# A change to a kernel

A Trainium2 kernel in Tile. Each change is traced through the code before it is run; then its result is given, and at the end why.

## The inputs

From the reference program:

~~~python
D_MODEL = 1024
BATCH = 1
SEQ = 256
DEPTH = 2
N_A_LAYERS = DEPTH // 2
N_B_LAYERS = DEPTH - N_A_LAYERS
HEAD_DIM = 64
SB_HEADS = D_MODEL // HEAD_DIM
NSA_HEADS = D_MODEL // HEAD_DIM
NSA_KV_HEADS = 4
NSA_GROUP = NSA_HEADS // NSA_KV_HEADS
N_BRANCHES = 3
ROPE_DIMS = HEAD_DIM // 4
ROPE_THETA = 500000.0
D_FF = -(-8 * D_MODEL // (3 * 256)) * 256
Q_BLOCK = 128
SEL_Q_BLOCK = 64
CMP_BLOCK = 32
CMP_STRIDE = 16
CMP_HIDDEN = 4 * HEAD_DIM
SEL_BLOCK = 64
N_SEL = 8
N_LOCAL_SEL = 2
WINDOW = 512
EPS = 1e-6
NEG = -1e30
FORCE = 1e4
kernel_name = 'hybrid_stickbreak_nsa_yoco'
_drawn_inputs = setup_inputs
def setup_inputs(seed: int = 0) -> dict:
    key = jax.random.key(seed)
    ks = jax.random.split(key, 22)
    f32 = jnp.float32
    def dense(k, shape):
        return jax.random.normal(k, shape, f32) * shape[-2] ** -0.5
    def gain(k, shape):
        return 1.0 + 0.02 * jax.random.normal(k, shape, f32)
    H, G, Dh = NSA_HEADS, NSA_KV_HEADS, HEAD_DIM
    return {
        'x': jax.random.normal(ks[0], (BATCH, SEQ, D_MODEL), f32),
        'ffn1_norm': gain(ks[1], (DEPTH, D_MODEL)),
        'ffn1_w_in': dense(ks[2], (DEPTH, D_MODEL, 2 * D_FF)),
        'ffn1_w_out': dense(ks[3], (DEPTH, D_FF, D_MODEL)),
        'mix_norm': gain(ks[4], (DEPTH, D_MODEL)),
        'ffn2_norm': gain(ks[5], (DEPTH, D_MODEL)),
        'ffn2_w_in': dense(ks[6], (DEPTH, D_MODEL, 2 * D_FF)),
        'ffn2_w_out': dense(ks[7], (DEPTH, D_FF, D_MODEL)),
        'sb_w_qkv': dense(ks[8], (N_A_LAYERS, D_MODEL, 3 * SB_HEADS * Dh)),
        'sb_w_out': dense(ks[9], (N_A_LAYERS, SB_HEADS * Dh, D_MODEL)),
        'kv_norm': gain(ks[10], (D_MODEL,)),
        'nsa_w_kv': dense(ks[11], (D_MODEL, 2 * N_BRANCHES * G * Dh)),
        'nsa_k_norm': gain(ks[12], (N_BRANCHES, Dh)),
        'cmp_pos_k': 0.1 * jax.random.normal(ks[13], (CMP_BLOCK, Dh), f32),
        'cmp_pos_v': 0.1 * jax.random.normal(ks[14], (CMP_BLOCK, Dh), f32),
        'cmp_k_w1': dense(ks[15], (CMP_BLOCK * Dh, CMP_HIDDEN)),
        'cmp_k_w2': dense(ks[16], (CMP_HIDDEN, Dh)),
        'cmp_v_w1': dense(ks[17], (CMP_BLOCK * Dh, CMP_HIDDEN)),
        'cmp_v_w2': dense(ks[18], (CMP_HIDDEN, Dh)),
        'nsa_w_in': dense(ks[19], (N_B_LAYERS, D_MODEL, H * Dh + N_BRANCHES * H)),
        'nsa_q_norm': gain(ks[20], (N_B_LAYERS, Dh)),
        'nsa_w_out': dense(ks[21], (N_B_LAYERS, H * Dh, D_MODEL)),
    }
def setup_inputs(seed=0):
    import zlib
    import numpy as np
    out = dict(_drawn_inputs(seed))
    spreads = {}
    factors = {'ffn1_norm': 4.698,
     'mix_norm': 4.026,
     'ffn2_norm': 5.656,
     'kv_norm': 8.0,
     'nsa_k_norm': 8.0,
     'cmp_pos_k': 8.0,
     'cmp_pos_v': 23.049,
     'nsa_q_norm': 8.0}
    for name, (base, spread) in spreads.items():
        noise = np.random.default_rng([zlib.crc32(name.encode()), seed]).standard_normal(out[name].shape)
        drawn = base * np.exp(spread * noise) if base else spread * noise
        out[name] = __import__('jax').numpy.asarray(drawn.astype(out[name].dtype))
    for name, factor in factors.items():
        out[name] = (out[name] * factor).astype(out[name].dtype)
    return out
~~~

## The kernel

This version passes the check below. Parts that the changes do not touch are left out, as marked.

~~~python
from contextlib import ExitStack
import numpy as np
import concourse.bass as bass
import concourse.tile as tile
from concourse import mybir
F32 = mybir.dt.float32
R = mybir.dt.float32r
BF = mybir.dt.bfloat16
AF = mybir.ActivationFunctionType
OP = mybir.AluOpType
AX = mybir.AxisListType
PSUM = bass.MemoryType.PSUM
P = 128
S = 256
# ... lines 15 to 22 stand in the diff
G = 4
DH = 64
NC_ = 15
EPS = 1e-6
NEG = -1e30
# ... lines 28 to 37 left out
V_G = 0
# ... lines 39 to 42 left out
V_N = V_PV + 40
Q_BLOCKS = [[0, 1], [2, 3, 4], [5, 6, 7]]
Q_COLS = [304, 384, 384]
def _head(p, hh):
    return (2 * (p // 4) + hh) * 4 + p % 4
class Pair:
# ... lines 49 to 62 stand in the diff
        self.loads, self.need, self.order = [], [], {}
        seen = {}
        for u, x in enumerate(units):
            if isinstance(x, tuple):
                pair, form, q = x
                if pair not in seen:
                    seen[pair] = len(self.loads)
                    self.loads += [(pair, b, y) for b in range(4) for y in range(2)]
                y = 1 if form in ("12s", "22s") else q
                self.need.append(seen[pair] + 2 * Pair.NEEDS[form] + y + 1)
            else:
                self.order[u] = len(self.order)
                self.loads.append(u)
                self.need.append(len(self.loads))
        self.rank = sorted(self.order, key=self.order.get)
    def raw_tile(self, u):
        if u not in self.raw:
            self.raw[u] = self.pool.tile([P, 1024], F32, tag="wraw", bufs=self.raws, name=f"wraw{u}")
        return self.raw[u]
    def load_part(self, j, parts, u):
        src = self.units[u]
        n = src.shape[-1]
        sl = slice(j * n // parts, (j + 1) * n // parts)
        self.nc.sync.dma_start(self.raw_tile(u)[:, sl], src[:, sl])
    def load(self):
        if self.nl >= len(self.loads):
            return False
        x = self.loads[self.nl]
        if isinstance(x, tuple):
            pair, b, q = x
# ... lines 93 to 99 stand in the diff
            if i >= self.raws and self.rank[i - self.raws] >= self.ns:
                return False
            self.load_part(0, 1, x)
        self.nl += 1
        return True
    def ahead(self, n):
        u = min(self.ns + n, len(self.units) - 1)
        while self.nl < self.need[u]:
            if not self.load():
                return
    def split_part(self, u, j, parts):
        if u not in self.hi:
            self.hi[u] = self.pool.tile([P, 1024], R, tag="wh", bufs=self.bufs, name=f"wh{u}")
            self.lo[u] = self.pool.tile([P, 1024], R, tag="wl", bufs=self.bufs, name=f"wl{u}")
        sl = slice(j * 1024 // parts, (j + 1) * 1024 // parts)
        raw = self.raw.pop(u) if j == parts - 1 else self.raw[u]
        self.nc.scalar.activation(self.hi[u][:, sl], raw[:, sl], AF.Copy)
        self.nc.vector.tensor_tensor(self.lo[u][:, sl], raw[:, sl], self.hi[u][:, sl].bitcast(F32), op=OP.subtract)
        self.ns += j == parts - 1
    def form(self, pair, form, q):
        nc, raw = self.nc, pair.raw
        if form == "12s" and q == 0:
            nc.vector.tensor_tensor(raw[0], raw[0], raw[1], op=OP.add)
        if form == "22s" and q == 0:
            nc.vector.tensor_tensor(raw[0], raw[0], raw[3], op=OP.add)
            nc.gpsimd.dma_start(raw[1], raw[3], accum_op=OP.add)
        return raw[Pair.BASE[form]][:, q * 1024:(q + 1) * 1024]
    def pump(self, slack=1, low=LOW):
        u = self.ns
        if u >= (self.limit if slack else len(self.units)) or u >= self.nd + self.bufs - slack:
            return False
        self.ahead(0)
        if self.nl < self.need[u]:
            return False
        nc = self.nc
        x = self.units[u]
        hi = self.hi[u] = self.pool.tile([P, 1024], R, tag="wh", bufs=self.bufs, name=f"wh{u}")
        lo = self.lo[u] = self.pool.tile([P, 1024], R, tag="wl", bufs=self.bufs, name=f"wl{u}")
        prio = self.tc.cur_priority
        self.tc.cur_priority = prio + low
        if isinstance(x, tuple):
            n, raw = 1024, self.form(*x)
# ... lines 142 to 149 stand in the diff
        self.ns += 1
        self.ahead(AHEAD)
        return True
    def done(self, n=1):
        self.nd += n
    def take(self):
        u = self.nt
        while self.ns < u + 1:
            assert self.pump(0)
# ... lines 159 to 168 stand in the diff
PAIRS = {k: len({x[0] for x in v if x[0] in "ABCD"}) for k, v in PLANS.items()}
PRODUCT = {"1": "11", "5": "12s", "2": "21", "6": "22s", "3": "22", "7": "12t", "4": "21s"}
def build(tc, ctx, a, out):
    nc = tc.nc
    pr = ctx.enter_context(tc.tile_pool(name="pr", bufs=1, side="right"))
    pr.tile([P, 40], F32, name="padr")
    cp = ctx.enter_context(tc.tile_pool(name="cp", bufs=1))
    wp = ctx.enter_context(tc.tile_pool(name="wp", bufs=1, side="right"))
    rp = ctx.enter_context(tc.tile_pool(name="rp", bufs=1))
# ... lines 178 to 182 left out
    def accs(name):
        return [acc(f"{name}{i}") for i in range(2)]
    def zbank(name):
        return ps.tile([P, 512], F32, tag="z", bufs=2, name=name)
# ... lines 187 to 189 left out
        nc.tensor.matmul(o, xh, wh, start=start, stop=False, skip_group_check=True)
        nc.tensor.matmul(o, xh, wl, start=False, stop=False, skip_group_check=True)
        nc.tensor.matmul(o, xl, wh, start=False, stop=stop, skip_group_check=True)
    units = []
    def add(name, n=None):
        w = a[name]
        units.extend(w[i] for i in range(w.shape[0] if n is None else n))
# ... lines 197 to 204 stand in the diff
                units.extend(blk[4 * int(j) + i] for i in n)
            elif x[0] == "c":
                units.extend(out_[2 * int(x[1:]) + i] for i in range(2))
# ... lines 208 to 214 stand in the diff
    add_ffn(1, 0)
    for i in range(2):
        units.extend(a["sbv"][j] for j in range(4 * i, 4 * i + 4))
        units.extend(a["sbqk"][j] for j in range(8 * i, 8 * i + 8))
# ... lines 219 to 238 stand in the diff
    cst = cp.tile([P, C_N], F32, name="cst")
    w2 = cp.tile([P, 2, 2, DH], F32, name="w2")
    nc.scalar.dma_start(vec[:, 0:V_KN], a["vec"][:, 0:V_KN])
    for k in range(4):
        if k < 3:
            nc.sync.dma_start(xT[:, k:k + 1 + k // 2, :], a["xT"][:, k:k + 1 + k // 2, :])
        for u in range(2):
            W.load_part(k % 2, 2, u + 2 * (k // 2))
    W.nl = 4
    nc.sync.dma_start(xT[:, 4:8, :], a["xT"][:, 4:8, :])
    W.load()
    wz = rp.tile([P, P], BF, tag="sqs", bufs=1, name="wz")
# ... lines 251 to 259 left out
    negU = cp.tile([P, P], R, name="negU")
    negO = cp.tile([P, P], R, name="negO")
    msb = cp.tile([P, P], BF, name="msb")
    mns = cp.tile([P, 320], BF, name="mns")[:, 0:288]
    def consts():
        msk = rp.tile([P, 2, S], F32, tag="hg", bufs=4, name="msk").rearrange("p a b -> p (a b)")
# ... lines 266 to 274 left out
    def square(t, hf):
        if hf == 0:
            ssq[t] = rp.tile([P, 16], F32, tag="ssq", bufs=4, name="ssq")
        sc = rp.tile([P, 512], BF, tag="sqs", bufs=1, name="sqs")
# ... lines 279 to 288 left out
    def split_h(src, t, hf, gi, dst):
        hg = rp.tile([P, 4, P], F32, tag="hg", bufs=4, name="hg")
        dst.parts[t, hf] = hg
        c0 = V_G + gi * 8 + hf * 4
        nc.vector.tensor_tensor(hg, src, vec[:, c0:c0 + 4].unsqueeze(2).to_broadcast([P, 4, P]), op=OP.mult)
        hi = dst[0][:, hf * 4:hf * 4 + 4, t * P:(t + 1) * P]
        lo = dst[1][:, hf * 4:hf * 4 + 4, t * P:(t + 1) * P]
        nc.scalar.activation(hi, hg, AF.Copy)
        nc.vector.tensor_tensor(lo, hg, hi.bitcast(F32), op=OP.subtract)
# ... lines 298 to 307 left out
    class HT:
        def __init__(self, name):
            self.name, self.t, self.parts = name, None, {}
        def __getitem__(self, i):
            if self.t is None:
                self.t = rp.tile([P, 2, 8, S], R, tag="hT", bufs=2, name=f"hT_{self.name}")
            return self.t[:, i]
    def tail(mm, o, fac, targets):
        rs = [None, None]
        for hf in range(2):
# ... lines 318 to 330 left out
        if targets:
            square(1, 0)
            tsplit(0, 1, targets)
# ... lines 334 to 336 left out
        if not targets:
# ... lines 338 to 341 left out
        rs[1] = rstd(1)
        return rs, [lambda: tsplit(1, 0, targets), lambda: tsplit(1, 1, targets)]
    def proj_block(n, hT, first, post, o):
        w = {}
        def piece(i, u2, t):
            if post:
                post.pop(0)()
            for u in (2 * u2, 2 * u2 + 1):
                if u not in w:
                    w[u] = W.take()
                wh, wl = w[u]
                for c in range(2):
                    k = u * 2 + c
                    mm3(o[t], hT[0][:, k, t * P:(t + 1) * P], hT[1][:, k, t * P:(t + 1) * P],
                        wh[:, c * n:(c + 1) * n], wl[:, c * n:(c + 1) * n], k == 0, k == 7)
                if t == 1:
                    W.done()
                W.pump()
        order = [(u, t) for t in range(2) for u in range(2)] if first and post else [(u, t) for u in range(2) for t in range(2)]
        return [lambda i=i, u=u, t=t: piece(i, u, t) for i, (u, t) in enumerate(order)]
    def token_diag(rs):
        d = rp.tile([P, 256], F32, tag="sqs", bufs=1, name="diag")
        for t in range(2):
            nc.vector.tensor_scalar(d[:, t * P:(t + 1) * P], ident, rs[t][:, 2:3], None, op0=OP.mult)
        return d
    def token_row(d, dst):
        p = aux("rB")
        nc.tensor.matmul(p[:, 0:256], negO.bitcast(F32), d, start=True, stop=True)
        nc.scalar.activation(dst[:, 0:256], p[:, 0:256], AF.Copy, scale=0.125)
# ... lines 371 to 395 stand in the diff
            def gtrans(j):
                p = aux("gTp")
                for c in range(2):
                    for t in range(2):
                        nc.tensor.transpose(p[:, c * 256 + t * P:c * 256 + (t + 1) * P],
                                            gs[j, t][:, c * P:(c + 1) * P], ident)
                pv = p.rearrange("p (c t) -> p c t", c=2)
                gp, c0 = part(j)
                hi, lo = gp[0][:, c0:c0 + 2, :], gp[1][:, c0:c0 + 2, :]
                nc.scalar.activation(hi, pv, AF.Copy)
                nc.vector.tensor_tensor(lo, pv, hi.bitcast(F32), op=OP.subtract)
            def twin():
                o = [accs("a"), [zbank(f"b{i}") for i in range(2)]]
                ws = []
                for u in range(4):
                    for j in range(2):
                        wh, wl = W.take()
                        ws.append((wh, wl))
                    for c in range(2):
                        k = 2 * u + c
                        for j in range(2):
                            wh, wl = [x[:, c * 512:(c + 1) * 512] for x in ws[j]]
                            for i, (x, w) in enumerate(((hT[0], wh), (hT[1], wh), (hT[0], wl))):
# ... lines 419 to 422 left out
                    W.done(2)
                    for _ in range(2):
                        W.pump()
                start()
# ... lines 427 to 453 stand in the diff
                    v.tensor_tensor(xf[1][:, i], d[i], xf[0][:, i].bitcast(F32), op=OP.subtract)
                return xf
            B, SN = {}, {}
            def product(x, m):
                i = "ABCD".index(x)
                j0 = NB - 2 * PAIRS[l] + 2 * i
                if m == 1:
                    B["a"], B["c"] = zbank("pa"), zbank("pc")
# ... lines 462 to 464 left out
                k0, t = {1: (0, 0), 2: (4, 0), 4: (4, 1)}.get(m, (0, 0))
                f = {5: 0, 6: 1, 7: 2, 3: 3}.get(m)
                for q in range(2):
                    wh, wl = W.take()
                    for c in range(2):
                        k = 2 * q + c
                        if f is None:
                            xh, xl = [hT[y][:, k0 + k, t * P:(t + 1) * P] for y in range(2)]
                        else:
                            xh, xl = [y[:, f, k, :] for y in forms[0]]
                        mm3(o, xh, xl, wh[:, c * 512:(c + 1) * 512], wl[:, c * 512:(c + 1) * 512],
                            k == 0 and m in (1, 2, 5), k == 3 and m in (2, 3, 4))
# ... lines 477 to 489 stand in the diff
                    nc.vector.tensor_tensor(SN[0], o, SN[0], op=OP.add)
                    nc.scalar.activation(SN[0], SN[0], AF.Silu, scale=rs[0][:, 0:1])
                elif m == 3:
                    nc.vector.tensor_tensor(SN[1], o, SN[1], op=OP.add)
                    gated(0, SN[1], SN[0])
                elif m == 7:
                    nc.vector.tensor_tensor(SN[2], o, SN[2], op=OP.add)
                else:
                    nc.scalar.activation(sn(3), o, AF.Silu, scale=rs[1][:, 0:1])
                    gated(1, SN[2], SN[3])
            live = {}
            def step(x):
                if x[0] == "b":
# ... lines 503 to 509 stand in the diff
                        pc.pop(0)()
                        if len(pc) < 2:
# ... lines 512 to 517 stand in the diff
                    if not oo:
                        oo.extend([accs("o0"), accs("o1")])
                    chunk(2 * int(x[1:]))
                    chunk(2 * int(x[1:]) + 1)
                else:
                    product(x[0], int(x[1]))
            forms, oo, ws = [], [], {}
            def mm(k, t, hf, o=None):
# ... lines 526 to 528 left out
                gp, c0 = part(k // 2)
                c = c0 + k % 2
                mm3(oo[t][hf], gp[0][:, c, t * P:(t + 1) * P], gp[1][:, c, t * P:(t + 1) * P],
                    wh[:, hf * 512:hf * 512 + 512], wl[:, hf * 512:hf * 512 + 512], k == 0, k == 2 * NB - 1)
            def chunk(k):
                for t in range(2):
                    for hf in range(2):
# ... lines 536 to 560 stand in the diff
                ws[k] = W.take()
            if not targets:
                fin = [oo[1][1][:, 0:256], zbank("fin")[:, 0:256]]
                sl = slice(768, 1024)
                nc.vector.scalar_tensor_tensor(h[:, 1, sl], oo[1][1][:, 256:512], half[1], h[:, 1, sl], op0=OP.mult,
                                               op1=OP.add)
            def last(t, hf):
                if not targets and t == 1 and hf == 1:
                    for i, x in enumerate(fin):
                        for k in range(n, n + 4):
                            gp, c0 = part(k // 2)
                            c = c0 + k % 2
# ... lines 573 to 576 left out
                        nc.vector.scalar_tensor_tensor(h[:, 1, sl], x, half[1], h[:, 1, sl], op0=OP.mult, op1=OP.add)
# ... lines 578 to 583 left out
            return tail(last, oo, half, targets)
    def stick(hT, rs, post, targets):
        tc.keep_in_program_order(nc.scalar.preload_act_table_set("natural_log_exp_and_others"))
        with tc.tile_pool(name="sb", bufs=1) as sp:
            oT = [sp.tile([P, 8, S], R, name="oTh"), sp.tile([P, 8, S], R, name="oTl")]
            vp = [[sp.tile([P, 2, 4, 192], R, name=f"vp{i}{x}") for x in "hl"] for i in range(2)]
# ... lines 590 to 594 left out
            def v_evac(i, o):
                for t in range(2):
                    for hh in range(2):
                        hi, lo = [x[:, t, :, hh * 128:hh * 128 + 64] for x in vp[i]]
                        src = o[t].rearrange("p (q b d) -> p q b d", q=4, b=2)[:, :, hh, :]
                        nc.scalar.activation(hi, src, AF.Copy, scale=rs[t][:, 0:1])
                        nc.vector.scalar_tensor_tensor(lo, src, rs[t][:, 0:1], hi.bitcast(F32), op0=OP.mult,
# ... lines 602 to 621 left out
            def evac(p, o):
# ... lines 623 to 625 left out
                for hh in range(2):
                    r, r2 = slice(hh * 64, hh * 64 + 64), slice(64 - hh * 64, 128 - hh * 64)
                    x = sp.tile([P, 768], R, tag=f"qkT{hh}", bufs=2, name="qkT")
                    hi = x[r, 256:768]
# ... lines 630 to 723 left out
            oo = [accs("o0"), accs("o1")]
            ws = []
            def mm(k, t, hf):
                while len(ws) <= k:
                    ws.append(W.take())
                wh, wl = ws[k]
                c = hf * 512
                mm3(oo[t][hf], oT[0][:, k, t * P:(t + 1) * P], oT[1][:, k, t * P:(t + 1) * P],
                    wh[:, c:c + 512], wl[:, c:c + 512], k == 0, k == 7)
            def chunk(k):
                for t in range(2):
                    for hf in range(2):
                        mm(k, t, hf)
                W.done()
                W.pump()
            sums(6)
            chunk(0)
            chunk(1)
            values(6)
            scores(7)
            chunk(2)
            chunk(3)
# ... lines 746 to 758 left out
            return tail(last, oo, [1.0, 1.0], targets)
    def kv_phase(hT, rs, post, st):
        kp = st["pool"]
        kD = st["kD"] = [kp.tile([P, G, 544], R, name=f"kD{x}") for x in "hl"]
# ... lines 763 to 773 stand in the diff
        sm = rp
        for x in range(2):
            nc.gpsimd.memset(V[x][:, :, :, :, 64:128].bitcast(F32), 0.0)
        prev = None
        def evac(b, o):
            for t in range(2):
                r = rs[t][:, 0:1]
                if b == 0:
                    nc.scalar.activation(KC[:, t, :], o[t], AF.Copy, scale=r)
                    continue
                nc.scalar.activation(KR[:, t, b - 1, :], o[t][:, 0:256], AF.Copy, scale=r)
                for ag in range(2):
                    src = o[t][:, 256 + ag * P:256 + (ag + 1) * P].rearrange("p (b d) -> p b d", d=64)
                    vv = V[0][:, ag, b - 1, t, :].rearrange("p (b d) -> p b d", d=64)[:, 0:3:2, :]
                    ll = V[1][:, ag, b - 1, t, :].rearrange("p (b d) -> p b d", d=64)[:, 0:3:2, :]
                    nc.scalar.activation(vv, src, AF.Copy, scale=r)
                    nc.vector.scalar_tensor_tensor(ll, src, r, vv.bitcast(F32), op0=OP.mult, op1=OP.subtract)
        for b in range(3):
            o = accs("kv")
            for i, f in enumerate(proj_block(512, hT, b == 0, post, o)):
                f()
                if b > 0 and i % 2 == 0:
                    tsplit(b - 1, i // 2, st["late"])
# ... lines 797 to 799 left out
        st["evac_last"] = lambda: evac(2, prev)
        X = {}
        def k_norm():
            sq = ksq
            kf = ta[:, 1024:2048]
            nc.gpsimd.tensor_tensor(sq, kf, kf, op=OP.mult)
            s = sm.tile([P, 16], F32, tag="kss", bufs=1, name="kss")[:, 0:16]
            nc.vector.tensor_reduce(s, sq.rearrange("p (n d) -> p n d", d=DH), axis=AX.X, op=OP.add)
            nc.vector.tensor_scalar(s, s, 1.0 / DH, EPS, op0=OP.mult, op1=OP.add)
            r = sm.tile([P, 16], F32, tag="ksr", bufs=1, name="ksr")[:, 0:16]
            nc.gpsimd.tensor_tensor(r, s, mhalf, op=OP.pow)
            X["r"] = r
        def k_scale():
            kv = KR.rearrange("p t b (g d) -> p (t b g) d", d=DH)
            nc.gpsimd.tensor_tensor(kv, kv, X["r"].unsqueeze(2).to_broadcast([P, 16, DH]), op=OP.mult)
            for t in range(2):
                for b in range(2):
                    g = vec[:, V_KN + DH * (b + 1):V_KN + DH * (b + 2)]
                    v = KR[:, t, b, :].rearrange("p (g d) -> p g d", d=DH)
                    nc.gpsimd.tensor_tensor(v, v, g.unsqueeze(1).to_broadcast([P, G, DH]), op=OP.mult)
# ... lines 820 to 823 left out
        def k_trans(ag):
# ... lines 825 to 829 left out
            for hh in range(2):
                src = p[hh * 64:hh * 64 + 64, :].rearrange("p (t c) -> p t c", t=2)
                kv = [[x[d * 64:d * 64 + 64, 2 * ag + hh, :].rearrange("p (t c) -> p t c", t=2)[:, :, 0:256]
                       for d in range(2)] for x in kD]
                for d in range(2):
                    nc.scalar.activation(kv[0][d], src, AF.Copy)
                for d in range(2):
                    nc.vector.tensor_tensor(kv[1][d], src, kv[0][hh].bitcast(F32), op=OP.subtract)
        def c_trans(i, gp):
            p = aux("xtp")
            src = KC[:, :, i * 256 + gp * P:i * 256 + (gp + 1) * P].rearrange("p t (g d) -> p t g d", d=DH)
            for r in range(2):
                nc.vector.tensor_copy(dup[:, :, :, r, :], src)
            for g in range(2):
                for t in range(2):
                    nc.tensor.transpose(p[:, g * 256 + t * P:g * 256 + (t + 1) * P],
                                        dup[:, t, g, :, :].rearrange("p r d -> p (r d)"), ident)
            pv = p.rearrange("p (g s) -> p g s", g=2)
            nc.scalar.activation(xt[0:64, 2 * gp:2 * gp + 2, :], pv[0:64], AF.Copy)
# ... lines 849 to 855 stand in the diff
                for g in range(G):
                    src = xt[:, g, ch * 16:ch * 16 + 240].rearrange("p (i c two) -> p c i two", c=8, two=2)[:, :, :, 0]
                    pos = vec[:, v0 + ch * 8:v0 + ch * 8 + 8].unsqueeze(2).to_broadcast([P, 8, 15])
                    nc.gpsimd.tensor_tensor(xb[:, ch * 8:ch * 8 + 8, g, 0:15], src, pos, op=OP.add)
            xv = tb[:, 1024:2048].rearrange("p (c m) -> p c m", c=16)
            hi, lo = [X["xb"][i].rearrange("p a (b c) -> p (a b) c", c=P)[:, :, y * 64:y * 64 + 64] for y in range(2)]
            nc.scalar.activation(hi, xv, AF.Copy)
            nc.vector.tensor_tensor(lo, xv, hi.bitcast(F32), op=OP.subtract)
        def c_hidden(q):
            if q == 0:
                X["o"] = aux("hid")
            o = X["o"]
            xb_ = [X["xb"][i].rearrange("p a b -> p (a b)") for i in range(2)]
            for u in range(2 * q, 2 * q + 2):
# ... lines 870 to 876 left out
                        nc.tensor.matmul(oi, x, wh[:, w0:w0 + 256], start=k == 0 and i == 0, stop=False,
                                         skip_group_check=True)
                        nc.tensor.matmul(oi, x, wl[:, w0:w0 + 256], start=False, stop=k == 15, skip_group_check=True)
                W.done()
# ... lines 881 to 887 stand in the diff
        def c_out():
            p = aux("hidT")
            for k in range(2):
# ... lines 891 to 897 stand in the diff
            o = aux("co")
            for i in range(2):
                for k in range(2):
                    nc.tensor.matmul(o[0:64, i * 64:i * 64 + 64], hT_[:, k, i * 64:i * 64 + 64], w2[:, i, k, :],
                                     start=(k == 0), stop=(k == 1))
            co = fp.tile([64, 2, 64], F32, tag="co", bufs=1, name="co")
            nc.vector.tensor_copy(co.rearrange("p a b -> p (a b)"), o[0:64, 0:128])
            X["co"] = [co[:, 0, :], co[:, 1, :]]
        def c_key():
            co = X["co"][0]
# ... lines 908 to 910 left out
            nc.vector.tensor_reduce(s[:, 0:1], sq, axis=AX.X, op=OP.add)
            nc.vector.tensor_scalar(s[:, 0:1], s[:, 0:1], 1.0 / DH, EPS, op0=OP.mult, op1=OP.add)
            nc.gpsimd.tensor_tensor(s[:, 1:2], s[:, 0:1], mhalf[0:64, 0:1], op=OP.pow)
            kd = X["kd"] = fp.tile([64, 2, 64], F32, tag="kd", bufs=1, name="kd")
            nc.vector.scalar_tensor_tensor(kd[:, 0, :], co, s[:, 1:2], vec[0:64, V_KN:V_KN + DH], op0=OP.mult,
# ... lines 916 to 918 left out
        def c_key_t():
            p = aux("kcT")
            nc.tensor.transpose(p[:, 0:64], X["kd"].rearrange("p a b -> p (a b)"), ident[0:64, 0:64])
            pv = p[:, 0:64].rearrange("p (g i) -> p g i", g=G)
            hi, lo = [x[:, :, 256:272] for x in kD]
            nc.scalar.activation(hi, pv, AF.Copy)
            nc.vector.tensor_tensor(lo, pv, hi.bitcast(F32), op=OP.subtract)
        def c_val_t():
            p = aux("vcT")
            for ag in range(2):
                nc.tensor.matmul(p[0:64, ag * 64:ag * 64 + 64], cst[0:64, C_SEL + ag * 64:C_SEL + ag * 64 + 64],
                                 X["co"][1], start=True, stop=True)
            pv = p[0:64, 0:128].rearrange("p (a d) -> p a d", a=2)
            for i in range(2):
                for hh in range(2):
                    m = cst[0:64, C_HH + 2 * i + hh:C_HH + 2 * i + hh + 1]
                    hi, lo = [x[:, :, i, hh * 64:hh * 64 + 64] for x in vcB]
                    nc.scalar.activation(hi, pv, AF.Copy, scale=m)
                    nc.vector.scalar_tensor_tensor(lo, pv, m, hi.bitcast(F32), op0=OP.mult, op1=OP.subtract)
# ... lines 938 to 945 stand in the diff
        t1 = rp.tile([P, 8, 16], F32, tag="rp1", bufs=1, name="rp1")[0:np_, 0:n, :]
        t2 = rp.tile([P, 8, 16], F32, tag="rp2", bufs=1, name="rp2")[0:np_, 0:n, :]
        cb = c.unsqueeze(1).to_broadcast([np_, n, 16])
        eng.tensor_tensor(t1, v[:, :, 0:16], cb, op=OP.mult)
# ... lines 950 to 952 left out
        eng.tensor_tensor(v[:, :, 0:16], t1, t2, op=OP.add)
    def nsa(hT, rs, post, targets, st):
        kD, V, vcB = st["kD"], st["V"], st["vcB"]
        tc.keep_in_program_order(nc.scalar.preload_act_table_set("natural_log_exp_and_others"))
        with tc.tile_pool(name="ns", bufs=1) as sp:
            qs = sp.tile([P, H, S], R, name="qs")
            oT = HT("o")
# ... lines 960 to 964 left out
            def q_evac(b, o):
# ... lines 966 to 969 left out
                for t in range(2):
                    ov = o[t][:, 0:n * DH].rearrange("p (n d) -> p n d", d=DH)
                    nc.vector.scalar_tensor_tensor(w[:, t, 0:n, 1, :], ov, rs[t][:, 0:1],
                                                   st["qg"].unsqueeze(1).to_broadcast([P, n, DH]),
                                                   op0=OP.mult, op1=OP.mult)
                    nc.scalar.activation(sq[:, t], ov, AF.Square, scale=rs[t][:, 0:1])
                    if b == 0:
                        nc.scalar.activation(gt[:, t, :], o[t][:, 256:304], AF.Exp, scale=rs[t][:, 2:3])
                hi, qv = w[:, :, 0:n, 0, :], w[:, :, 0:n, 1, :]
# ... lines 979 to 984 left out
                nc.vector.tensor_tensor(qv[:, :, :, 0:16], t1, t2, op=OP.add)
# ... lines 986 to 1015 left out
            def scores(n, banks=accs):
# ... lines 1017 to 1044 left out
                pr = Pm[n] = sp.tile([P, 768], F32, tag="P", bufs=4, name="P")
# ... lines 1046 to 1082 left out
            def ptrans(n):
                pr = Pm.pop(n)
# ... lines 1085 to 1099 left out
            def values(k):
# ... lines 1101 to 1115 left out
                hi, lo = [oT[y][:, 2 * sc:2 * sc + 2, :] for y in range(2)]
# ... lines 1117 to 1137 left out
            oo = None
# ... lines 1139 to 1146 left out
            def chunk(k):
                for t in range(2):
                    for hf in range(2):
                        mm(k, t, hf)
                W.done()
                W.pump()
# ... lines 1153 to 1156 left out
            for n in range(1, 16):
# ... lines 1158 to 1172 left out
                if n >= 12:
                    if n == 12:
                        oo = [accs("o0"), accs("o1")]
                    chunk(n - 12)
# ... lines 1177 to 1187 left out
            return tail(last, oo, [1.0, 1.0], targets)
    tc.keep_in_program_order(nc.scalar.preload_act_table_set("silu_and_others"))
    hT = HT("0")
    def split_x(k, n):
        for i in range(k, k + n):
            nc.scalar.activation(hT[0][:, i, :], xT[:, i, :], AF.Copy, scale=vec[:, i:i + 1])
            nc.vector.scalar_tensor_tensor(hT[1][:, i, :], xT[:, i, :], vec[:, i:i + 1], hT[0][:, i, :].bitcast(F32),
                                           op0=OP.mult, op1=OP.subtract)
# ... lines 1196 to 1204 left out
    W.pump(low=0)
# ... lines 1206 to 1209 left out
    nc.sync.dma_start(vec[:, V_KN:V_N], a["vec"][:, V_KN:V_N])
    nc.sync.dma_start(w2, a["w2"])
    rs = [None, None]
    def start():
        for t in range(2):
            for hf in range(2):
                square(t, hf)
            rs[t] = rstd(t)
        consts()
    def x_parts():
        for i in range(8):
            nc.vector.tensor_scalar(xT[:, i, :], xT[:, i, :], vec[:, i:i + 1], None, op0=OP.mult)
        return {(t, hf): xT[:, 4 * hf:4 * hf + 4, t * P:(t + 1) * P] for t in range(2) for hf in range(2)}
    n1 = HT("m0")
    rs, post = ffn("f10", hT, rs, [], [(1, n1)], start=start, parts=x_parts)
    n2 = HT("f20")
    rs, post = stick(n1, rs, post, [(2, n2)])
    n3 = HT("kv")
    n4 = HT("f11")
    rs, post = ffn("f20", n2, rs, post, [(3, n3)])
    with tc.tile_pool(name="kvp", bufs=1, side="right") as kp:
        st = {"pool": kp, "late": [(4, n4)]}
        fes = ExitStack()
        fp1 = st["fp"] = fes.enter_context(ffn_pool("f11"))
        qg = st["qg"] = kp.tile([P, DH], F32, name="qg")
# ... lines 1235 to 1241 stand in the diff
    ffn("f21", n6, rs, post, [])
def _consts():
    c = np.zeros((P, C_N), np.float32)
    i = np.arange(P)
    c[:, C_ID:C_ID + P] = np.eye(P)
# ... lines 1247 to 1262 left out
    co, si = tables(np.tile(end, G))
# ... lines 1264 to 1272 left out
def _layout(x):
# ... lines 1274 to 1278 left out
    o["xT"] = cc(xx.T.reshape(8, P, S).transpose(1, 0, 2))
    def w_in(w, n):
        v = w.reshape(4, 2, P, 2, NB, 256).transpose(4, 0, 2, 1, 3, 5)[:n]
# ... lines 1282 to 1309 left out
    c0 = np.concatenate([col(0), col(1), np.array(gates)])
    c1 = np.concatenate([col(p) for p in range(2, 8)])
# ... lines 1312 to 1314 left out
    vec = np.zeros((P, V_N), np.float32)
# ... lines 1316 to 1339 left out
~~~

## The check

Each version is built for the chip and then run in the instruction-level simulator with its race detector on. The run must end, and the outputs must be finite and agree with the reference within bounds. A version can fail by a data race, a semaphore race, a deadlock, NaN or inf, wrong values, a read of memory that it has not written, or a refusal by the build. The simulator fills memory that was never written with NaN and refuses most reads of bytes that still belong to an earlier tile. Tile gives a tile its slot at its first write; tiles of one tag take their slots in the order in which the code first writes them, while other ready work may be reordered; a deadlock over slots is found when the kernel is built.

## Change 1, to the kernel above

~~~diff
--- before.py
+++ after.py
@@ -15,8 +15,8 @@
 D = 1024
 FF = 2816
 NB = FF // 256
-J1 = 6
-CMP_J = 6
+S_HID = 11
+S_KEPT = 10
 LOW = 100
 AHEAD = 9
 H = 16
@@ -49,14 +49,14 @@
     FORMS = ["11", "12s", "21", "22s", "22", "12t", "21s"]
     BASE = {"11": 0, "12s": 0, "22s": 0, "21s": 0, "12t": 1, "21": 2, "22": 3}
     NEEDS = {"11": 0, "12s": 1, "21": 2, "22s": 3, "22": 3, "12t": 3, "21s": 3}
-    def __init__(self, name, src):
+    def __init__(self, name, src, turn):
         self.name, self.src, self.raw = name, src, {}
+        self.slot = [3, 2, 1, 0] if turn else [0, 1, 2, 3]
 class Weights:
     def __init__(self, tc, pool, units, raws, bufs):
         self.tc, self.nc, self.pool, self.units = tc, tc.nc, pool, units
         self.raws, self.bufs = raws, bufs
         self.raw, self.hi, self.lo = {}, {}, {}
-        self.on_pool = ()
         self.kept = None
         self.limit = len(units)
         self.nl = self.ns = self.nt = self.nd = 0
@@ -93,7 +93,7 @@
             if self.kept is None:
                 return False
             if q == 0:
-                pair.raw[b] = self.kept.tile([P, 2048], F32, tag=f"wk{b}", bufs=2 if b < 2 else 1, name=f"wk{b}{pair.name}")
+                pair.raw[b] = self.kept.tile([P, 2048], F32, tag=f"wk{pair.slot[b]}", bufs=1, name=f"wk{b}{pair.name}")
             self.nc.sync.dma_start(pair.raw[b][:, q * 1024:(q + 1) * 1024], pair.src[2 * b + q])
         else:
             i = self.order[x]
@@ -142,8 +142,7 @@
         else:
             n, raw = x.shape[-1], self.raw.pop(u)
         nc.scalar.activation(hi[:, 0:n], raw[:, 0:n], AF.Copy)
-        e = nc.gpsimd if u in self.on_pool else nc.vector
-        e.tensor_tensor(lo[:, 0:n], raw[:, 0:n], hi[:, 0:n].bitcast(F32), op=OP.subtract)
+        nc.vector.tensor_tensor(lo[:, 0:n], raw[:, 0:n], hi[:, 0:n].bitcast(F32), op=OP.subtract)
         if isinstance(x, tuple) and x[1:] == ("22s", 1):
             nc.gpsimd.dma_start(x[0].raw[0], x[0].raw[2], accum_op=OP.add)
         self.tc.cur_priority = prio
@@ -159,10 +158,12 @@
         self.nt += 1
         return self.hi.pop(u), self.lo.pop(u)
 PLANS = {
-    "f10": "b2.0 g0 x b2.1 g1 A1 g2 A5 b3.0 A2 A6 b3.1 A3 b4.0 A7 b4.1 A4 B1 g3 B5 g4 c0 B2 g5 B6 c1 g6 B3 c2 B7 c3 B4 "
+    "f10": "b2.0 g0 x b2.1 g1 A1 A2 b3.0 g2 A5 b3.1 A6 b4.0 A3 A7 b4.1 A4 B1 g3 B5 g4 c0 B2 g5 B6 c1 g6 B3 c2 B7 c3 B4 "
            "c4 C1 C5 c5 g7 C2 C6 g8 c6 C3 C7 c7 C4 c8 g9 g10",
     "f20": "b0 x A1 A2 b1.0 g0 A5 b1.1 A6 b2.0 g1 A3 A7 b2.1 A4 B1 B5 g2 c0 g3 B2 B6 g4 c1 B3 B7 c2 B4 "
            "C1 C5 c3 g5 C2 C6 g6 c4 C3 C7 c5 C4 D1 D5 c6 g7 D2 D6 g8 D3 D7 c7 D4 c8 g9 g10",
+    "f11": "b0.0 s b0.1 s b1.0 s g0 b1.1 s b2.0 s g1 b2.1 s b3.0 s g2 b3.1 s g3 c0 s b4.0 s b4.1 s c1 g4 s b5.0 s b5.1 "
+           "c2 g5 s b6.0 s b6.1 x s A1 g6 A2 s c3 s A5 A6 s A3 c4 s A7 c5 A4 B1 B5 g7 c6 B2 g8 B6 B3 B7 c7 B4 c8 g9 g10",
 }
 PLANS = {k: v.split() for k, v in PLANS.items()}
 PLANS["f21"] = PLANS["f20"]
@@ -197,8 +198,13 @@
     def add_ffn(s, l):
         name = f"f{s}{l}"
         blk, out_, pr = a[f"f{s}i{l}"], a[f"f{s}o{l}"], a[f"f{s}p{l}"]
-        pairs = {}
+        pairs, sides = {}, 0
         for x in PLANS[name]:
+            if x == "s":
+                q, sides = sides - S_HID, sides + 1
+                if 0 <= q < 4:
+                    units.extend(a["cmp"][2 * q + y] for y in range(2))
+                continue
             if x[0] == "b":
                 j, _, u = x[1:].partition(".")
                 n = range(2 * int(u), 2 * int(u) + 2) if u else range(4)
@@ -208,7 +214,7 @@
             elif x[0] not in "gx":
                 if x[0] not in pairs:
                     i = "ABCD".index(x[0])
-                    pairs[x[0]] = Pair(f"{name}{i}", [pr[8 * i + y] for y in range(8)])
+                    pairs[x[0]] = Pair(f"{name}{i}", [pr[8 * i + y] for y in range(8)], i % 2)
                 units.extend((pairs[x[0]], PRODUCT[x[1]], q) for q in range(2))
         units.extend(out_[i] for i in range(2 * NB - 4, 2 * NB))
     units.extend(a["f1i0"][4 * (i % 2) + i // 2] for i in range(8))
@@ -219,20 +225,12 @@
     add("sbo")
     add_ffn(2, 0)
     add("kv")
-    f1i1 = [a["f1i1"][i] for i in range(4 * NB)]
-    units.extend(f1i1[:4 * CMP_J])
-    cw = len(units)
-    for i in range(4):
-        units.extend(a["cmp"][j] for j in range(2 * i, 2 * i + 2))
-        units.extend(f1i1[4 * CMP_J + 2 * i:4 * CMP_J + 2 * i + 2])
-    units.extend(f1i1[4 * CMP_J + 8:])
-    add("f1o1")
+    add_ffn(1, 1)
     add("nsi0"), add("nsi1")
     nso = len(units)
     add("nso")
     add_ffn(2, 1)
     W = Weights(tc, wp, units, raws=5, bufs=6)
-    W.on_pool = {cw, cw + 2}
     h = rp.tile([P, 2, D], F32, name="h")
     xT = rp.tile([P, 2, 8, S], F32, tag="hT", bufs=2, name="xT")[:, 0]
     vec = cp.tile([P, V_N], F32, name="vec")
@@ -371,25 +369,20 @@
         nc.scalar.activation(dst[:, 256:512], p[:, 0:256], AF.Copy)
     def ffn_pool(l):
         return tc.tile_pool(name=f"ffn{l}", bufs=1)
-    def ffn(l, hT, rs, post, targets, side=(), pool=None, start=None, parts=None):
+    def ffn(l, hT, rs, post, targets, side=(), pool=None, start=None, parts=None, room=None):
         side = list(side)
+        nside = len(side)
         with ExitStack() as es:
             fp = pool or es.enter_context(ffn_pool(l))
             gT, gs = {}, {}
-            plan = PLANS.get(l)
+            small = bool(side)
             def part(j):
-                if plan:
-                    if j not in gT:
-                        gT[j] = [fp.tile([P, 2, S], R, tag=f"gT{x}", bufs=6, name=f"gT{x}{l}") for x in "hl"]
-                    return gT[j], 0
-                i = int(j >= J1)
-                if i not in gT:
-                    gT[i] = [fp.tile([P, 2 * (NB - J1 if i else J1), S], R, tag=f"gT{x}{i}", bufs=1,
-                                     name=f"gT{x}{i}{l}") for x in "hl"]
-                return gT[i], 2 * (j - J1 * i)
+                if j not in gT:
+                    gT[j] = [fp.tile([P, 2, S], R, tag=f"gT{x}", bufs=5 if small else 7, name=f"gT{x}{l}") for x in "hl"]
+                return gT[j], 0
             def gate(j, t, o):
-                sil = fp.tile([P, 256], F32, tag="sil", bufs=2, name="sil")
-                g = fp.tile([P, 256], F32, tag="g", bufs=5 if start else 4, name="g")
+                sil = fp.tile([P, 256], F32, tag="sil", bufs=1 if small else 2, name="sil")
+                g = fp.tile([P, 256], F32, tag="g", bufs=3 if small else 5 if start else 4, name="g")
                 nc.scalar.activation(sil, o[t][:, 0:256], AF.Silu, scale=rs[t][:, 0:1])
                 nc.vector.tensor_tensor(g, o[t][:, 256:512], sil, op=OP.mult)
                 gs[j, t] = g
@@ -427,27 +420,14 @@
                 for j in range(2):
                     for t in range(2):
                         gate(j, t, o[j])
-            def block(j, post=(), at=None):
-                o = accs("a")
-                for i, f in enumerate(proj_block(512, hT, True, post, o)):
-                    f()
-                    if i == 2:
-                        gate(j, 0, o)
-                    if i == 1 and side:
-                        side.pop(0)()
-                    if i in at:
-                        at[i]()
-                if side:
-                    side.pop(0)()
-                gate(j, 1, o)
             def xforms(A):
                 v = nc.vector
-                d = [fp.tile([P, 4, P], F32, tag=f"S{i}", bufs=1, name=f"xs{i}") for i in range(4)]
+                d = [A[1, 1], A[0, 0], A[1, 0], A[0, 1]]
                 v.tensor_tensor(d[0], A[1, 1], A[1, 0], op=OP.subtract)
+                v.tensor_tensor(d[2], A[0, 0], A[1, 0], op=OP.subtract)
                 v.scalar_tensor_tensor(d[1], d[0], -1.0, A[0, 0], op0=OP.mult, op1=OP.subtract)
-                v.tensor_tensor(d[2], A[0, 0], A[1, 0], op=OP.subtract)
                 v.scalar_tensor_tensor(d[3], d[1], -1.0, A[0, 1], op0=OP.mult, op1=OP.subtract)
-                t = rp.tile([P, 2, 8, S], R, tag="hT", bufs=2, name=f"xf{l}")
+                t = room() if room else rp.tile([P, 2, 8, S], R, tag="hT", bufs=2, name=f"xf{l}")
                 xf = [t[:, i].rearrange("p a b -> p (a b)").rearrange("p (f k s) -> p f k s", f=4, k=4) for i in range(2)]
                 for i in (0, 1, 3, 2):
                     nc.scalar.activation(xf[0][:, i], d[i], AF.Copy)
@@ -477,13 +457,12 @@
                     W.done()
                     W.pump()
                 def sn(i):
-                    SN[i] = fp.tile([P, 512], F32, tag=f"S{i}", bufs=1, name=f"S{i}")
+                    SN[i] = fp.tile([P, 512], F32, tag=f"S{i % 3}", bufs=1 if small else 2, name=f"S{i}")
                     return SN[i]
                 def gated(t, y, z):
-                    g = fp.tile([P, 512], F32, tag=f"G{t}", bufs=1, name="G")
-                    nc.vector.scalar_tensor_tensor(g, y, -1.0, z, op0=OP.mult, op1=OP.mult)
-                    for y in range(2):
-                        gs[j0 + y, t] = g[:, y * 256:(y + 1) * 256]
+                    nc.vector.scalar_tensor_tensor(y, y, -1.0, z, op0=OP.mult, op1=OP.mult)
+                    for i in range(2):
+                        gs[j0 + i, t] = y[:, i * 256:(i + 1) * 256]
                 if m in (1, 5, 6):
                     nc.scalar.activation(sn({1: 0, 5: 2, 6: 1}[m]), o, AF.Copy)
                 elif m == 2:
@@ -503,7 +482,7 @@
                     kind, _, u = x[1:].partition(".")
                     j = int(kind)
                     if j not in live:
-                        o = accs("a")
+                        o = [zbank(f"a{i}") for i in range(2)] if oo else accs("a")
                         live[j] = proj_block(512, hT, True, post, o), o
                     pc, o = live[j]
                     for _ in range(2 if u else 4):
@@ -512,6 +491,10 @@
                             gate(j, 1 - len(pc), o)
                 elif x[0] == "g":
                     gtrans(int(x[1:]))
+                elif x == "s":
+                    side.pop(0)()
+                    if nside - len(side) == S_KEPT + 1:
+                        W.kept = fp
                 elif x[0] == "x":
                     forms.append(xforms(parts() if parts else hT.parts))
                 elif x[0] == "c":
@@ -536,25 +519,12 @@
                         mm(k, t, hf)
                 W.done()
                 W.pump()
-            if plan:
-                W.kept = fp
+            W.kept = None if small else fp
             if start:
                 twin()
-            if plan:
-                for x in plan:
-                    step(x)
-                W.kept = None
-            else:
-                block(0, post, {})
-                for j in range(1, NB):
-                    block(j, (), {1: lambda j=j: gtrans(j - 1)})
-                while side:
-                    side.pop(0)()
-                oo.extend([accs("o0"), accs("o1")])
-                for k in range(2 * NB - 4):
-                    chunk(k)
-                    if k == 0:
-                        gtrans(NB - 1)
+            for x in PLANS[l]:
+                step(x)
+            W.kept = None
             half = [rs[t][:, 1:2] for t in range(2)]
             n = 2 * NB - 4
             for k in range(n, n + 4):
@@ -763,11 +733,11 @@
         V = st["V"] = [kp.tile([P, 2, 2, 2, 192], R, name=f"V{x}") for x in "hl"]
         vcB = st["vcB"] = [kp.tile([64, 2, 2, P], R, name=f"vcB{x}") for x in "hl"]
         fp = st["fp"]
-        ta = fp.tile([P, 2560], F32, tag="gTh1", bufs=1, name="kva")
-        tb = fp.tile([P, 2560], F32, tag="gTl1", bufs=1, name="kvb")
+        ta = fp.tile([P, 2048], F32, tag="wk1", bufs=1, name="kva")
+        tb = fp.tile([P, 2048], F32, tag="wk3", bufs=1, name="kvb")
         KC = ta[:, 0:1024].rearrange("p (t c) -> p t c", t=2)
         KR = ta[:, 1024:2048].rearrange("p (t b c) -> p t b c", t=2, b=2)
-        dup = ta[:, 2048:2560].rearrange("p (t g r d) -> p t g r d", t=2, g=2, r=2)
+        dup = fp.tile([P, 512], F32, tag="S0", bufs=1, name="dup").rearrange("p (t g r d) -> p t g r d", t=2, g=2, r=2)
         xt = tb[:, 0:1024].rearrange("p (g s) -> p g s", g=G)
         xb = tb[:, 1024:2048].rearrange("p (c g i) -> p c g i", c=16, g=G)
         ksq = tb[:, 1024:2048]
@@ -849,7 +819,7 @@
             nc.scalar.activation(xt[64:128, 2 * gp:2 * gp + 2, 0:255], pv[64:128, :, 1:256], AF.Copy)
         def c_blocks(i):
             if i == 0:
-                X["xb"] = HT("xb")
+                X["xb"] = st["xb"] = HT("xb")
                 nc.gpsimd.memset(xb, 0.0)
             v0 = V_PK if i == 0 else V_PV
             for ch in range(2):
@@ -881,7 +851,7 @@
                 W.pump()
             if q < 3:
                 return
-            hid = X["hid"] = fp.tile([64, 512], F32, tag="hid", bufs=1, name="hid")
+            hid = X["hid"] = fp.tile([P, 512], F32, tag="S1", bufs=1, name="hid")[0:64, :]
             nc.scalar.activation(hid, o[64:128, :], AF.Copy)
             nc.vector.tensor_tensor(hid, o[0:64, :], hid, op=OP.add)
             nc.scalar.activation(hid, hid, AF.Silu)
@@ -891,7 +861,7 @@
                 for i in range(2):
                     nc.tensor.transpose(p[:, k * P + i * 64:k * P + i * 64 + 64],
                                         X["hid"][:, i * 256 + k * P:i * 256 + (k + 1) * P], ident[0:64, 0:64])
-            hT_ = X["hidT"] = fp.tile([P, 2, P], F32, tag="hid", bufs=1, name="hidT")
+            hT_ = X["hidT"] = fp.tile([P, 512], F32, tag="S1", bufs=1, name="hidT")[:, 0:256].rearrange("p (a b) -> p a b", a=2)
             nc.vector.tensor_copy(hT_.rearrange("p a b -> p (a b)"), p[:, 0:256])
         def c_out2():
             hT_ = X["hidT"]
@@ -938,8 +908,7 @@
         side = [lambda: (st["evac_last"](), c_trans(0, 0)), lambda: c_trans(0, 1), lambda: c_blocks(0), k_norm,
                 lambda: c_trans(1, 0), lambda: c_trans(1, 1), lambda: c_blocks(1), k_scale,
                 k_rope, lambda: k_trans(0), lambda: k_trans(1)]
-        while len(side) < 2 * CMP_J - 1:
-            side.append(lambda: None)
+        assert len(side) == S_HID
         side += [lambda q=q: c_hidden(q) for q in range(4)] + [lambda: None, c_out, c_out2, lambda: (c_key(), c_val_t()), c_key_t]
         return side
     def rope_on(v, np_, n, c, s, eng=nc.gpsimd):
@@ -1235,7 +1204,7 @@
         nc.vector.tensor_scalar(qg, vec[:, V_QN:V_QN + DH], 0.125, None, op0=OP.mult)
         side = kv_phase(n3, rs, post, st)
         n5 = HT("m1")
-        rs, post = ffn("f11", n4, rs, post, [(5, n5)], side, fp1)
+        rs, post = ffn("f11", n4, rs, post, [(5, n5)], side, fp1, room=lambda: st["xb"].t)
         fes.close()
         n6 = HT("f21")
         rs, post = nsa(n5, rs, post, [(6, n6)], st)
~~~

### Trace

1. The hunks in order.
 - Constants: `J1`, `CMP_J` go; `S_HID = 11`, `S_KEPT = 10` come.
 - `Pair.slot` reverses the slot names for odd pairs; tags `wk0..wk3` all become `bufs=1`.
 - `on_pool` goes; the lo subtraction is always on `nc.vector`.
 - `PLANS`: f10 is reordered, and f11 gets a plan with `s` steps.
 - `add_ffn` places the `cmp` units by counting `s`; f11 uses `add_ffn(1, 1)`.
 - `ffn`: one `gT` tag pair with 5 or 7 buffers; `sil`, `g` counts change; `block` goes.
 - `xforms`: `d` is no longer four `S{i}` tiles but the inputs `A` themselves; `t` comes from `room()` or tag `hT`.
 - `sn` folds to `S{i % 3}`; `gated` writes into its operand `y` instead of a `G` tile.
 - `step`: PSUM banks for `b` come from tag `z` once `oo` exists; `s` runs a side step and may set `W.kept`.
 - `kv_phase`: `ta`, `tb` use `wk1`, `wk3`; `dup`, `hid`, `hidT` use `S0`, `S1`; `st["xb"]` is kept for `room`.

2. Pair slots. In f10, A has slots 0,1,2,3 for b = 0..3, and B has 3,2,1,0. B's b=0 takes `wk3`, where A's b=3 lay. A's b=3 is used by forms 22 and 12t/21s. The order A1 A2 A5 A6 A3 A7 A4 ends with form `21s`, whose BASE is 0. So `wk3` is free after form 22 (A3) and the `22s` reads, and `wk0` last. B's b=3 takes `wk0`, needed only by B6. Loads are issued by `ahead` and wait for the slot. That is a delay, with no cycle visible in the printed lines.

3. f11 side count. First plan line: s after b0.0, b0.1, b1.0, b1.1, b2.0, b2.1, b3.0, b3.1, c0, b4.0, b4.1, g4, b5.0, which is 13. Second line: g5, b6.0, x, A2, c3, A6, c4, which is 7. The total is 20. The list holds 11 + 4 + 5 = 20. The 12th `s` has `sides` = 11, so q = 0 and two `cmp` units are appended there, as `c_hidden(0)` takes two. The counts agree.

4. `W.kept = fp` after the 11th side step, `k_trans(1)`. By then `KC`, `KR` in `ta` and `xt`, `xb` in `tb` have had their last readers written (`c_blocks(1)` is the 7th, `k_trans(1)` the 11th). Pair A's `wk1` and `wk3` tiles come later in their tags. This closes.

5. f11 block numbers: PAIRS is 2, NB = 11, so `j0` = 7 for A and 9 for B; plain blocks are b0..b6. All of g0..g10 appear. f11 `xforms` takes `room()` = `st["xb"].t`, created at `c_blocks(0)`. Its last reads are in `c_hidden(3)`, the 15th side step; `x` stands before the 16th. The overwrite follows those reads in the tracked accesses.

6. `xforms` arithmetic in place. Old: d0 = A11−A10, d1 = −d0−A00, d2 = A00−A10, d3 = −d1−A01. New order: A11 := A11−A10; A10 := A00−A10, reading old A00 and old A10; A00 := −d0−A00, reading old A00; A01 := −d1−A01. Each operand is still old when needed, so the values are the same. Moving d2 up is what protects A00.

7. Where does `A` live, and what slot does `t` want? In f20 and f21 `A` is `hT.parts`, the `hg` tiles, outside tag `hT`. In f10 the call is `ffn("f10", hT, ..., start=start, parts=x_parts)`, with no `room`. `x_parts` returns `xT[:, 4 * hf:4 * hf + 4, t * P:(t + 1) * P]`, so all four `d` are slices of `xT`.

8. Tag `hT` at that point has `bufs=2`:
 - tile 1: `xT = rp.tile([P, 2, 8, S], F32, tag="hT", bufs=2, name="xT")[:, 0]`, first written by the input DMAs;
 - tile 2: `hT = HT("0")`, created in `split_x` by `hT[0][:, i, :]`, through `rp.tile(... tag="hT", bufs=2 ...)`;
 - tile 3: `t = room() if room else rp.tile([P, 2, 8, S], R, tag="hT", bufs=2, name=f"xf{l}")`, first written by `nc.scalar.activation(xf[0][:, i], d[i], AF.Copy)` with i = 0.

9. Can tile 3 get a slot before that activation? Tile 1's release needs every accessor of `xT` finished. The accessors include this activation itself, since `d[0]` is `A[1, 1]`, a slice of `xT`. They also include the later ones, down to `v.tensor_tensor(xf[1][:, i], d[i], ...)`, which reads `xT` and writes tile 3. Thus tile 3's first writer waits for a release that waits for that same writer.

10. Can tile 2 free a slot instead? Plan f10 has A1, A2, A4 after `x`. In `product`, f is None for m in 1, 2, 4, and `xh, xl = [hT[y][:, k0 + k, t * P:(t + 1) * P] ...]` reads tile 2. Blocks b3 and b4 read `hT` through `proj_block` too. Could those reads be scheduled ahead of the `x` writes? The products A5, A6, A3, A7 read `forms[0]`, and their units interleave with the others in `W` through a 6-deep `wh`/`wl` ring. Six buffers hold three products: weights for A7, b4 and A4 come after those of A5, A6 and A3. Those earlier weights are released only once matmuls reading `xf` have run. So tile 2 cannot finish before tile 3 exists, and reordering gives no way out.

11. Why the former version escapes: there `d` was four `fp` tiles `S0..S3`. The four vector instructions were the last readers of `xT`, and tile 1's slot came free before `xf[0]` was written. The change moves the source into the very slot the destination needs.

12. Remaining places. `gated` in place: y is S1 or S2, later read by `gtrans`. In f11 with `bufs=1`, B5 writes `S2` before g7 and g8 in code order. g7 and g8 do not depend on B5's evacuation, so other ready work can move ahead; the printed lines show no certain cycle there. SN[3] shares `S0` with SN[0], whose last read, `gated(0, ...)` at m = 3, precedes m = 4.

13. Space. The f10 pool was 24+2+5+8+4+48 = 91 KiB and is now 28+2+5+12+32 = 79 KiB. f11 is near 63 KiB plus about 33 KiB in `kvp`, above its former size. The fixed total cannot be formed, because `C_N` and other lines are left out. A refusal for space is possible but not shown.

14. Weighing. The in-place arithmetic, the side counts and the unit order hold. The slot cycle on tag `hT` in f10 is certain on every schedule, and it comes in the first FFN. The builder is expected to find that `xf` waits for `xT` and `xT` waits for the reads that fill `xf`. Space in f11 is the lesser risk. The forecast is a deadlock over slots found at build.

Verdict before the run: it deadlocks (chance of passing: 6 in 100).

### Result

The version deadlocked.

~~~text
DeadlockException: Deadlock detected!
Tile xff10_445 (needed by I-446, InstActivation from kernel.py::433) is waiting for a slot of tag 'hT' of pool 'rp' (bufs=2); all of that tag's slots are held by hT_0_120, xT_76.
Tile wk2f101_691 (needed by I-692, InstDMACopy from kernel.py::97) is waiting for a slot of tag 'wk1' of pool 'ffnf10' (bufs=1); all of that tag's slots are held by wk1f100_226.
Tile wk3f101_694 (needed by I-695, InstDMACopy from kernel.py::97) is waiting for a slot of tag 'wk0' of pool 'ffnf10' (bufs=1); all of that tag's slots are held by wk0f100_223.
Tile wraw45_808 (needed by I-809, InstDMACopy from kernel.py::86) is waiting for a slot of tag 'wraw' of pool 'wp' (bufs=5); all of that tag's slots are held by wraw30_551, wraw31_579, wraw38_697, wraw39_725, wraw44_779.
Tile wh28_687 (needed by I-689, InstActivation from kernel.py::144) is waiting for a slot of tag 'wh' of pool 'wp' (bufs=6); all of that tag's slots are held by wh18_521, wh19_535, wh22_587, wh23_608, wh26_660, wh27_677.
Tile wk2f102_1084 (needed by I-1085, InstDMACopy from kernel.py::97) is waiting for a slot of tag 'wk2' of pool 'ffnf10' (bufs=1); all of that tag's slots are held by wk1f101_664.
Tile wk3f102_1087 (needed by I-1088, InstDMACopy from kernel.py::97) is waiting for a slot of tag 'wk3' of pool 'ffnf10' (bufs=1); all of that tag's slots are held by wk0f101_623.
If the tiles on a line above must be live at the same time, raise bufs= for their tag or give some of them another tag.
  line 1306, in kernel: program(nc, arrays)
  line 1299, in program: with tile.TileContext(nc) as tc, ExitStack() as ctx:
~~~

## Trying a fix

Steps 8 and 9 found this: `xff10_445`, first written by I-446, needs the slot of `xT_76`, whose slices it reads; `hT_0_120` holds the other. Only f10 passes `parts`, so only there do the differences need tiles outside `hT`; the folded `S` tags can hold them.

~~~diff
--- before.py
+++ after.py
@@ -423,5 +423,8 @@
             def xforms(A):
                 v = nc.vector
-                d = [A[1, 1], A[0, 0], A[1, 0], A[0, 1]]
+                if parts:
+                    d = [fp.tile([P, 4, P], F32, tag=f"S{i % 3}", bufs=2, name=f"xs{i}") for i in range(4)]
+                else:
+                    d = [A[1, 1], A[0, 0], A[1, 0], A[0, 1]]
                 v.tensor_tensor(d[0], A[1, 1], A[1, 0], op=OP.subtract)
                 v.tensor_tensor(d[2], A[0, 0], A[1, 0], op=OP.subtract)
~~~

The four subtractions become the last reads of `xT`, so its slot frees before `xf[0]` is written. The four tiles fit the six `S0` to `S2` slots, equal in size, before A1 and add no space. The other blocked tiles should follow. Risks remain in f11: its unseen space total, live `hg` tiles, and B5 waiting on `S2` until g7 and g8 have run. These weigh less than the cured cycle. Chance of passing: 72 in 100.

The patched version passed the check.

The run confirms that moving the four differences out of `xT` removes the deadlock, in the check and not on a chip. The patch cures the fault. In f10 it gives up the in-place form, and A1's `sn(0)`, the third tile of `S0`, waits for the last read of `xs0`. The rest of the change stays, and no other printed place needs mending.

## Why change 1 failed

Tile's rule decides this: a slot is freed only after every access of the tile in it. A tile whose first writer reads the slot's present holder can never take that slot. Before the change the four differences lay in tiles of the FFN pool, so the vector instructions that wrote them ended the reads of `xT` ahead of the first write of `xf`.

On a chip. The build stops while the instructions are being ordered, so no program exists and nothing reaches a chip.

The trace in hindsight. Steps 7 to 9 decided it, step 10 closed the other slot, and step 11 names what protected the older code.

False in step 2: "A's b=3 is used by forms 22 and 12t/21s"; the forms are 22s and 22, since `BASE` puts 12t on 1 and 21s on 0. Also "needed only by B6"; B3 reads it as well.

False in step 10: "weights for A7, b4 and A4 come after those of A5, A6 and A3"; b4.0 stands before A3, and b4.1 after.

The patched version settles three doubts, since it leaves the lines in question as they were and passes. The `wk` waits of step 2 were a delay, so the `wk` lines of the message followed from the `hT` cycle. The reuse of `S2` in f11, step 12, does not deadlock. The space of step 13 suffices, with f10 still at 79 KiB.

To carry over. When a change makes scratch tiles into views of an input, find the tag of that input and of the next tile written from it: if they share a full tag and no other slot of it can come free first, the writer waits for a slot that its own read keeps.
